# A change to a kernel

A Trainium2 kernel in raw Bass. Each change is traced through the code before it is run; then its result is given, and at the end why.

## The inputs

From the reference program:

~~~python
D_MODEL = 1024
BATCH = 1
SEQ = 512
DEPTH = 1
DEC_BATCH = 8
DEC_SEQ = 4
PAST_LEN = 4096
PAGE_SIZE = 128
D_MIX = D_MODEL
D_MLSTM = D_MIX // 2
MH = 4
DH = D_MLSTM // MH
D_S5 = D_MIX // 4
S5_CH = 16
S5_G = D_S5 // S5_CH
S5_P = 64
D_CONV = D_MIX - D_MLSTM - D_S5
CONV_W = 3
D_FF = ((8 * D_MODEL // 3 + 127) // 128) * 128
CHUNK = 64
EPS = 1e-6
SPLIT_SIZES = (D_MLSTM, D_MLSTM, D_MLSTM, D_MLSTM, MH, MH, D_S5, D_CONV, D_CONV, D_CONV)
PROJ_W = sum(SPLIT_SIZES)
kernel_name = "hymba_style_mlstm_s5_shortconv_macaron"
_drawn_inputs = setup_inputs
def setup_inputs(seed: int = 0) -> dict:
    key = jax.random.key(seed)
    ks = jax.random.split(key, 32)
    f32 = jnp.float32
    nrm = lambda k, shp, s: jax.random.normal(k, shp, f32) * s
    L = DEPTH
    a_im = jnp.broadcast_to(jnp.pi * jnp.arange(S5_P, dtype=f32), (L, S5_G, S5_P))
    fg_base = jnp.broadcast_to(jnp.linspace(3.0, 6.0, MH, dtype=f32), (L, MH))
    return {
        "x_prompt": nrm(ks[0], (BATCH, SEQ, D_MODEL), 1.0),
        "x_sample": nrm(ks[1], (DEC_BATCH, DEC_SEQ, D_MODEL), 1.0),
        "state_mlstm_C": nrm(ks[2], (L, DEC_BATCH, MH, DH, DH), 0.1),
        "state_mlstm_n": nrm(ks[3], (L, DEC_BATCH, MH, DH), 0.1),
        "state_mlstm_m": nrm(ks[4], (L, DEC_BATCH, MH), 0.5),
        "state_s5_re": nrm(ks[5], (L, DEC_BATCH, S5_G, S5_P), 0.5),
        "state_s5_im": nrm(ks[6], (L, DEC_BATCH, S5_G, S5_P), 0.5),
        "state_conv": nrm(ks[7], (L, DEC_BATCH, CONV_W - 1, D_CONV), 1.0),
        "ffn1_w1": nrm(ks[8], (L, D_MODEL, D_FF), D_MODEL ** -0.5),
        "ffn1_w3": nrm(ks[9], (L, D_MODEL, D_FF), D_MODEL ** -0.5),
        "ffn1_w2": nrm(ks[10], (L, D_FF, D_MODEL), D_FF ** -0.5),
        "ffn2_w1": nrm(ks[11], (L, D_MODEL, D_FF), D_MODEL ** -0.5),
        "ffn2_w3": nrm(ks[12], (L, D_MODEL, D_FF), D_MODEL ** -0.5),
        "ffn2_w2": nrm(ks[13], (L, D_FF, D_MODEL), D_FF ** -0.5),
        "norm_g": 1.0 + nrm(ks[14], (L, 6, D_MODEL), 0.02),
        "w_in": nrm(ks[15], (L, D_MODEL, PROJ_W), D_MODEL ** -0.5),
        "ig_bias": nrm(ks[16], (L, MH), 0.1),
        "fg_bias": fg_base + nrm(ks[17], (L, MH), 0.1),
        "s5_a_re": -0.5 + nrm(ks[18], (L, S5_G, S5_P), 0.01),
        "s5_a_im": a_im + nrm(ks[19], (L, S5_G, S5_P), 0.01),
        "s5_log_dt": jax.random.uniform(ks[20], (L, S5_G), f32, math.log(0.001), math.log(0.1)),
        "s5_b_re": nrm(ks[21], (L, S5_G, S5_P, S5_CH), (2 * S5_CH) ** -0.5),
        "s5_b_im": nrm(ks[22], (L, S5_G, S5_P, S5_CH), (2 * S5_CH) ** -0.5),
        "s5_c_re": nrm(ks[23], (L, S5_G, S5_CH, S5_P), (2 * S5_P) ** -0.5),
        "s5_c_im": nrm(ks[24], (L, S5_G, S5_CH, S5_P), (2 * S5_P) ** -0.5),
        "s5_d": nrm(ks[25], (L, D_S5), 1.0),
        "w_glu": nrm(ks[26], (L, D_S5, D_S5), D_S5 ** -0.5),
        "conv_w": nrm(ks[27], (L, CONV_W, D_CONV), CONV_W ** -0.5),
        "mix_g": 1.0 + nrm(ks[28], (L, D_MIX), 0.02),
        "w_out": nrm(ks[29], (L, D_MIX, D_MODEL), D_MIX ** -0.5),
    }
def setup_inputs(seed=0):
    import zlib
    import numpy as np
    out = dict(_drawn_inputs(seed))
    spreads = {}
    factors = {}
    for name, (base, spread) in spreads.items():
        noise = np.random.default_rng([zlib.crc32(name.encode()), seed]).standard_normal(out[name].shape)
        drawn = base * np.exp(spread * noise) if base else spread * noise
        out[name] = __import__('jax').numpy.asarray(drawn.astype(out[name].dtype))
    for name, factor in factors.items():
        out[name] = (out[name] * factor).astype(out[name].dtype)
    return out
~~~

## The kernel

This version passes the check below. Parts that the changes do not touch are left out, as marked.

~~~python
from contextlib import ExitStack
import numpy as np
import concourse.bass as bass
from concourse import mybir
F32 = mybir.dt.float32
F32R = mybir.dt.float32r
I32 = mybir.dt.int32
ALU = mybir.AluOpType
ACT = mybir.ActivationFunctionType
P = 128
D_MODEL, SEQ, DEC_BATCH, DEC_SEQ = 1024, 512, 8, 4
MH, DH, S5_G, S5_P, S5_CH, D_CONV, CONV_W = 4, 128, 16, 64, 16, 256, 3
D_FF = 2816
EPS = 1e-6
TS = DEC_BATCH * DEC_SEQ
T = SEQ + TS
HALF = T // 2
KD = D_MODEL // P
FT = D_FF // P
PARTS = (8, 8, 6)
assert sum(PARTS) == FT
UNIT = KD * P
NT = SEQ // P
NTT = NT + 1
LAST = T - P
SJ = S5_G * S5_P // P
CH = SEQ // 2
WBLK = [sum(SEQ - P * i for i in range(j)) for j in range(NT + 1)]
# ... lines 29 to 31 left out
M_GATE, M_U, M_Q, M_K, M_V, M_CG, M_HC, M_BG, M_O, M_END = 0, 1, 3, 7, 11, 15, 17, 19, 21, 25
FFN_UNITS = 2 * FT + KD * len(PARTS)
MIX_BASE = FFN_UNITS
OUT_BASE = MIX_BASE + M_END
FFN2_BASE = OUT_BASE + KD
PRM = {}
# ... lines 38 to 55 left out
def build(nc, A):
    with ExitStack() as ctx:
# ... lines 58 to 64 left out
        def sem(name):
            return ctx.enter_context(nc.semaphore(name))
        ps = ctx.enter_context(nc.psum_tensor("ps", [P, 8, 512], F32))
        psf = ps[:].rearrange("p b c -> p (b c)")
        x = sb("x", [P, KD, T])
        xh = sb("xh", [P, KD, T], F32R)
        xl = sb("xl", [P, KD, T], F32R)
# ... lines 72 to 74 left out
        act_t = sb("act_t", [P, 2, T])
        dve_t = sb("dve_t", [P, 2, T])
# ... lines 77 to 84 left out
        stat = sb("stat", [P, 64])
# ... lines 86 to 101 left out
        ut = mix("ut", 2, T)
# ... lines 103 to 110 left out
        cg = mix("cg", 2, T)
        zp = mix("zp", 2, SEQ + 2)
        zs = mix("zs", 2, DEC_BATCH, DEC_SEQ + 2)
        gl = mix("gl", 2, T)
        mbc_at = arena_at + 4 * used[0]
        mbc = mix("mbc", MH, T)
# ... lines 117 to 130 left out
        cst2 = sb("cst2", [P, NCST2], at=cg_at)
        sel, tpos = cst2[:, 0:MH * P], cst2[:, MH * P:]
# ... lines 133 to 138 stand in the diff
        vw = sb("vw", [P, 2, NT, P + 1], at=y_at + 4 * 3072)
        qs = sb("qs", [P, TS], at=y_at + 4 * 4104)
# ... lines 141 to 147 left out
        prm_ = {n: prm[:, a:b] for n, (a, b) in PRM.items()}
        cst_ = {n: cst[:, a:b] for n, (a, b) in CST.items()}
        ident, ones = cst_["ident"], cst_["ones"]
        norm_g = prm_["norm_g"].rearrange("p (n k) -> p n k", n=6)
# ... lines 152 to 154 left out
        h0 = prm_["h0"].rearrange("p (r j b) -> p r j b", r=2, j=SJ)
        conv0 = prm_["conv0"].rearrange("p (c b w) -> p c b w", c=2, w=2)
# ... lines 157 to 162 stand in the diff
            return t.rearrange("p (a c) -> p a c", a=2)
        def pair(b):
# ... lines 165 to 170 stand in the diff
        hi_done = sem("hi_done")
        split_done = sem("split_done")
        unit_used = sem("unit_used")
        xf_ready = sem("xf_ready")
        xh_ready = sem("xh_ready")
        xl_ready = sem("xl_ready")
        a_ready = sem("a_ready")
        bc_evac = sem("bc_evac")
# ... lines 179 to 185 left out
        xsq_ready = sem("xsq_ready")
        xsq_used = sem("xsq_used")
        xacc_ready = sem("xacc_ready")
        x_new = sem("x_new")
        stat_done = sem("stat_done")
        var_ready = sem("var_ready")
        std_ready = sem("std_ready")
        rcol_ready = sem("rcol_ready")
        bc_done = sem("bc_done")
# ... lines 195 to 197 left out
        x_in = [sem(f"x_in{i}") for i in range(4)]
# ... lines 199 to 205 left out
        e_sin = sem("e_sin")
# ... lines 207 to 212 stand in the diff
        bu_s = sem("bu_s")
        bus_evac = sem("bus_evac")
        hs_ready = sem("hs_ready")
        mb_done = sem("mb_done")
        mb_evac = sem("mb_evac")
# ... lines 218 to 227 left out
        glu_sig = sem("glu_sig")
        outb_ready = sem("outb_ready")
        conv_used = sem("conv_used")
        outc_ready = sem("outc_ready")
        nat_done = sem("nat_done")
        nat_evac = sem("nat_evac")
        d_ready = sem("d_ready")
        w_exp = sem("w_exp")
        w_ready = sem("w_ready")
        sc_done = sem("sc_done")
        p_ready = sem("p_ready")
# ... lines 239 to 252 left out
        def _(spe):
# ... lines 254 to 282 left out
            spe.dma_start(prm[:, gains.stop:], A["prm"][:, gains.stop:]).then_inc(prm_in, 16)
            spe.dma_start(cst2[:], A["cst2"]).then_inc(prm_in, 16)
            ffn(0, 0)
            for i in range(M_END):
# ... lines 287 to 293 stand in the diff
                    spe.wait_ge(prod_ready, SJ)
                    spe.dma_start(cs[:], A["cT"]).then_inc(cs_in, 16)
                    spe.wait_ge(s5_out, 1)
# ... lines 297 to 319 left out
        def _(act):
# ... lines 321 to 345 left out
            def ffn(f, u0, hb, yb, qb, before, inputs):
                prev = before
                for p, n in enumerate(PARTS):
# ... lines 349 to 365 left out
                        split(u0 + 3, (u0 + 1) % 2, half(3))
# ... lines 367 to 373 stand in the diff
                        for c in range(4):
# ... lines 375 to 397 left out
                    yb += KD
# ... lines 399 to 409 stand in the diff
                wait()
                if n >= 2:
                    act.wait_ge(xsq_used, n - 1)
                nc.scalar.activation(act_t[:, n % 2], src, ACT.Square).then_inc(xsq_ready, 1)
            def hi_part(kk):
                e = cnt["xs"]
                cnt["xs"] += 1
# ... lines 417 to 441 stand in the diff
                    act.wait_ge(split_done, 2)
                    sqrt_table()
                act.wait_ge(x_in[kk // 2], 16)
# ... lines 445 to 451 left out
# ... lines 452 to 503 stand in the diff
            def weights(h):
                act.wait_ge(d_ready, h + 1)
                nc.scalar.activation(wgt[:, h, 0:WBLK[NT]], wgt[:, h, 0:WBLK[NT]], ACT.Exp, scale=-1.0).then_inc(w_exp, 1)
                nc.scalar.activation(wgt[0:TS, h, WBLK[NT]:], wgt[0:TS, h, WBLK[NT]:], ACT.Exp, scale=-1.0).then_inc(w_exp, 1)
            def natural(h):
# ... lines 509 to 512 left out
                nc.scalar.copy(vn[:, h], ps[:, 5, :].rearrange("p (a d) -> p a d", a=NT)).then_inc(nat_evac, 1)
            for s in range(2, M_END + 2):
                if s < M_END:
                    mix_split(s)
# ... lines 517 to 524 stand in the diff
                        nc.scalar.copy(bus[:, :, g::4], ps[:, 4 + g, 0:4 * TS].rearrange("p (r j t) -> p r j t", r=2, t=TS))\
                            .then_inc(bus_evac, 1)
# ... lines 527 to 533 stand in the diff
                    nc.scalar.copy(sbc[:], sv[:, 1]).then_inc(mb_evac, 1)
                    nc.scalar.copy(cols[:, 0:52], ps[:, 5, 0:52]).then_inc(mb_evac, 1)
                    nc.scalar.copy(cols[0:TS, 52:60], ps[0:TS, 5, 52:60]).then_inc(mb_evac, 1)
# ... lines 537 to 546 left out
            for m in range(2):
                act.wait_ge(glu_done, m + 1)
                act.wait_ge(conv_used, 4)
                nc.scalar.activation(halves(act_t[:, m]), pair(6 if m == 0 else 4), ACT.Sigmoid).then_inc(glu_sig, 1)
# ... lines 551 to 566 stand in the diff
                    hi_part(3 + h)
                if h < MH:
                    square(mbc[:, h], lambda: act.wait_ge(hso_ready, h + 1))
# ... lines 570 to 586 left out
        def _(dve):
            V = nc.vector
            chain = [0]
            def link(ins):
                chain[0] += 1
                ins.then_inc(dve_chain, 1)
                dve.wait_ge(dve_chain, chain[0])
# ... lines 594 to 624 left out
            def ffn(f, u0, hb, yb, qb, before, inputs, between=lambda p, n: None):
                prev = before
                for p, n in enumerate(PARTS):
# ... lines 628 to 672 left out
                    prev = [lambda yb=yb, p=p, last=last, u1=u1: down_evac(6, 0, yb, qb, u1 + 6, p, last, 0),
                            lambda yb=yb, p=p, last=last, u1=u1: down_evac(7, 1, yb, qb, u1 + 7, p, last, 2)]
                    u0 = u1 + KD
# ... lines 676 to 688 stand in the diff
                V.tensor_tensor(xl[:, kk], dve_t[:, e % 2], xh[:, kk].bitcast(F32), ALU.subtract).then_inc(xl_ready, 1)
            def scaled(tiles):
                last = None
                for kk, write in tiles:
                    e = cnt["xs"]
                    cnt["xs"] += 1
                    if e >= 2:
                        dve.wait_ge(xh_ready, e - 1)
                        dve.wait_ge(xl_ready, e - 1)
                    write(dve_t[:, e % 2])
                    if last:
# ... lines 700 to 712 stand in the diff
                                       ALU.subtract).then_inc(xl_ready, 1)
                cnt["xs"] += 1
            def token_scale(bank, width, at):
                n = cnt["norm"]
                cnt["norm"] += 1
                dve.wait_ge(stat_done, n + 1)
# ... lines 719 to 725 stand in the diff
            def ffn_scale(bank):
                n = cnt["norm"]
                cnt["norm"] += 1
                dve.wait_ge(stat_done, n + 1)
# ... lines 730 to 737 stand in the diff
                scale()
                bc = psf[:, 4 * 512:4 * 512 + T]
                for kk in range(KD + 1):
                    if kk < KD:
                        note(V.tensor_tensor(y[:, kk], y[:, kk], bc, ALU.mult))
                        done = chain[0]
                    if kk:
                        dve.wait_ge(dve_chain, before)
                        V.scalar_tensor_tensor(x[:, kk - 1], y[:, kk - 1], gpost[:, g, kk - 1:kk], x[:, kk - 1],
                                               ALU.mult, ALU.add).then_inc(x_new, 1)
                    if kk > 1:
                        after_x(kk - 2)
                    before = done
                after_x(KD - 1)
# ... lines 752 to 813 left out
            lo_part(MIX_BASE, MIX_BASE % 2)
# ... lines 815 to 835 stand in the diff
                    step(V.tensor_tensor(row(R_G), row(R_G), row(R_B), ALU.subtract))
                    step(V.tensor_copy(row(R_GM), row(R_G)))
# ... lines 838 to 842 left out
                    step(V.tensor_tensor(bt(R_GM), bt(R_G), bt(R_M)[:, :, DEC_SEQ - 1:].to_broadcast([MH, DEC_BATCH, DEC_SEQ]),
                                         ALU.subtract))
# ... lines 845 to 850 stand in the diff
                e_im = ei[:, j].unsqueeze(1).to_broadcast([P, 2, CH])
                if j == 0:
                    dve.wait_ge(f_ready, 1)
                else:
                    dve.wait_ge(xrot_ready, 2 * j)
                two = lambda t: t.rearrange("p (a c) -> p a c", a=2)
                xr, xi = two(ps[:, 4, :]), two(ps[:, 5, :])
                for n, (a, b) in enumerate(((xr, e_re), (xi, e_im), (xi, e_re), (xr, e_im))):
                    V.tensor_tensor(two(rot[:, n]), a, b, ALU.mult).then_inc(rot_ready, 1)
            def s5_scan(j):
# ... lines 861 to 888 left out
            def exponents(h):
# ... lines 890 to 899 left out
# ... lines 900 to 906 stand in the diff
                note(V.tensor_tensor(zp[:, c, 2:], cg[:, c, 0:SEQ], act_t[:, c, 0:SEQ], ALU.mult))
# ... lines 908 to 919 left out
# ... lines 920 to 926 stand in the diff
                V.memset(stat[:, 54:55], 0.0).then_inc(outc_ready, 1)
# ... lines 928 to 940 stand in the diff
                if s == 22:
                    dve.wait_ge(ys_done, SJ)
# ... lines 943 to 954 left out
                if s in (M_BG + 2, M_BG + 3):
                    conv_out(s - M_BG - 2)
# ... lines 957 to 977 stand in the diff
# ... lines 978 to 983 left out
            def add_memory(h, half):
# ... lines 985 to 987 left out
                dst = cs[:, h, b0:b0 + 4]
                V.tensor_tensor(dst, ps[:, 7, :].rearrange("p (b d) -> p b d", b=4), dst, ALU.add).then_inc(cps_used, 1)
            sample_q(0)
            for h in range(MH + 1):
# ... lines 992 to 999 left out
                if h >= 1:
                    n = cnt["norm"]
                    cnt["norm"] += 1
                    dve.wait_ge(stat_done, n + 1)
                    link(V.tensor_tensor(stat[:, 0:NTT], ps[:, 6, 0:NTT], stat[:, 40:40 + NTT], ALU.mult))
                    V.tensor_scalar(stat[:, 0:NTT], stat[:, 0:NTT], 1.0 / DH, EPS, ALU.mult, ALU.add).then_inc(var_ready, 1)
                if h < MH:
# ... lines 1007 to 1018 stand in the diff
# ... lines 1019 to 1058 left out
            def link(ins):
                chain[0] += 1
                ins.then_inc(pool_chain, 1)
                pool.wait_ge(pool_chain, chain[0])
# ... lines 1063 to 1230 left out
        def _(pe):
            mm = nc.tensor.matmul
            cnt = {"norm": 0, "sq": 0, "post": 0, "bc": 0, "acc": 0}
            def unit(par, bank, n, a_hi, a_lo, wait_k=None):
                for kk in range(n):
                    if wait_k:
                        wait_k(kk)
                    for i, (w, a) in enumerate(((wh, a_hi), (wh, a_lo), (wl, a_hi))):
                        for s in range(2):
                            last = mm(ps[:, bank + s, 0:HALF], w[par][:, kk * P:(kk + 1) * P],
                                      a[:, kk, s * HALF:(s + 1) * HALF], start=(kk == 0 and i == 0),
                                      stop=(kk == n - 1 and i == 2))
                last.then_inc(unit_used, 1)
            def ffn(u0, hb, yb, e0):
# ... lines 1245 to 1249 left out
                for p, n in enumerate(PARTS):
                    if p == 0:
                        up(u0, hb, 0, lambda kk: pe.wait_ge(xl_ready, e0 + kk + 1))
# ... lines 1253 to 1259 stand in the diff
                    with pe.Fori(1 if p == 0 else 0, n // 2) as i:
# ... lines 1261 to 1270 left out
                                 (lambda kk: pe.wait_ge(h_lo, hb + kk + 1)) if c == 0 else None)
# ... lines 1272 to 1281 stand in the diff
                pe.wait_ge(xsq_ready, cnt["sq"] + 1)
                token_sums(act_t[:, cnt["sq"] % 2], bank, i == 0, i == n - 1).then_inc(xsq_used, 1)
                cnt["sq"] += 1
# ... lines 1285 to 1319 stand in the diff
                ins.then_inc(mb_done, 1)
            def gate_turn():
                pe.wait_ge(mb_evac, 1)
                for r, src in enumerate((R_M, R_F)):
                    for h in range(MH):
                        at = (r * MH + h) * TS
# ... lines 1326 to 1331 left out
                for a in range(NTT):
                    lo = P * a if a < NT else LAST
# ... lines 1334 to 1343 left out
            def bu(j):
                if j == 0:
                    pe.wait_ge(mb_evac, 5)
                else:
                    pe.wait_ge(rot_ready, 4 * j)
                a = slice(32 * (j % 4), 32 * (j % 4) + 32)
                for bank, mat in ((4, "re"), (5, "im")):
                    ins = mm(ps[:, bank, :], bbd[mat][a, j // 4, :], ut[a, j // 4, 0:SEQ], start=True, stop=True)
                ins.then_inc(bu_done, 1)
            def s5_y(j):
                pe.wait_ge(hst_ready, j + 1)
                a = slice(32 * (j % 4), 32 * (j % 4) + 32)
                for r in range(2):
                    ins = mm(ps[a, 6 + j // 4, :], cbd[:, r, j, :], hst[:, r], start=(r == 0), stop=(r == 1))
                ins.then_inc(ys_done, 1)
            def s5_y_sample():
                pe.wait_ge(hs_ready, 1)
                pe.wait_ge(rot_ready, 4 * SJ)
                for j in range(SJ):
                    a = slice(32 * (j % 4), 32 * (j % 4) + 32)
                    for r in range(2):
                        ins = mm(ps[a, 4, (j // 4) * TS:(j // 4 + 1) * TS], cbd[:, 2 + r, j, :], hs[:, r, j],
                                 start=(r == 0), stop=(r == 1))
                ins.then_inc(yss_done, 1)
            def turn(h):
# ... lines 1369 to 1372 left out
                    nc.tensor.transpose(ps[:, 4, a * P:(a + 1) * P], k[:, h, a * P:(a + 1) * P], ident)
# ... lines 1374 to 1390 stand in the diff
            for m in range(2):
# ... lines 1392 to 1394 left out
                bank = 6 if m == 0 else 4
                wg = prm_["w_glu"].rearrange("p (k c) -> p k c", k=2)
                for kk in range(2):
                    for s in range(2):
                        ins = mm(ps[:, bank + s, 0:HALF], wg[:, kk, m * P:(m + 1) * P], gl[:, kk, s * HALF:(s + 1) * HALF],
                                 start=(kk == 0), stop=(kk == 1))
                ins.then_inc(glu_done, 1)
            pe.wait_ge(glu_sig, 1)
            for h in range(MH):
                nc.tensor.transpose(ps[0:TS, 6, h * P:(h + 1) * P], k[:, h, SEQ:], ident)
# ... lines 1405 to 1429 stand in the diff
                        c = slice(b * DEC_SEQ, (b + 1) * DEC_SEQ)
                        ins = mm(ps[:, 5, c], cs[:, h, b], qs[:, c], start=(b == 0), stop=False, skip_group_check=True)
                    ins.then_inc(inter_done, 1)
                    pe.wait_ge(st_evac, h)
                    pe.wait_ge(vw_ready, h + 1)
# ... lines 1435 to 1448 stand in the diff
                    own = wgt[0:TS, h, WBLK[NT]:]
                    mm(ps[:, 5, 0:TS], sn[0:TS, 1, h], own[:, P - TS:], start=False, stop=True, skip_group_check=True)
                    for a in range(NT):
                        for jb in range(a + 1):
                            at = WBLK[jb] + P * (a - jb)
                            mm(ps[:, 5, TS + a:TS + a + 1], wgt[:, h, at:at + P], ones, start=False, stop=(jb == a),
                               skip_group_check=True)
# ... lines 1456 to 1463 stand in the diff
                        mm(ps[:, 7, 0:P + 1], kn[:, h, a], vw[:, h % 2, a], start=(a == 0), stop=(a == NT - 1))
                    mm(ps[:, 7, P + 8:P + 8 + DEC_BATCH], sn[0:TS, 0, h], wkm[0:TS, h], start=True, stop=True)\
                        .then_inc(st_done, 1)
            for m in range(KD):
# ... lines 1468 to 1477 stand in the diff
    return w.reshape(rows, P, cols, P).transpose(2, 1, 0, 3).reshape(cols, P, rows * P)
# ... lines 1479 to 1514 left out
    at = np.cumsum([0, dm, dm, dm, dm, MH, MH, 256, 256, 256, 256])
# ... lines 1516 to 1573 left out
~~~

## The check

Each version is built for the chip and then run in the instruction-level simulator with its race detector on. The run must end, and the outputs must be finite and agree with the reference within bounds. A version can fail by a data race, a semaphore race, a deadlock, NaN or inf, wrong values, a read of memory that it has not written, or a refusal by the build. The simulator fills memory that was never written with NaN and refuses most reads of bytes that still belong to an earlier tile.

## Change 1, to the kernel above

~~~diff
--- before.py
+++ after.py
@@ -133,6 +133,7 @@
         acc = sb("acc", [P, T], at=mbc_at)
         bcs = sb("bcs", [P, T], at=mbc_at + 4 * T)
         pst = sb("pst", [P, MH, P + 1], at=hs_at)
+        msc = dve_t[:, 0]
         rows = sb("rows", [P, 8, T], at=y_at)
         kn = sb("kn", [P, MH, NT, P], at=y_at)
         sn = sb("sn", [P, 2, MH, P], at=y_at + 4 * 2048)
@@ -157,6 +158,7 @@
         n0 = prm_["n0"].rearrange("p (h b) -> p h b", h=MH)
         m0 = prm_["m0"][0:MH, :]
         R_G, R_F, R_E, R_B, R_GM, R_M, R_KEEP, R_BND = range(8)
+        S5_STEP = (11, 12, 13, 14, 16, 17, 18, 19)
         R_IN = 24
         LRE, DT, THETA, MAG, FF, FHI, FLO, IDEN, AR, AI, FRE, FIM, S0, S1, S2, S3, S4, S5 = range(18)
         def halves(t):
@@ -165,6 +167,8 @@
             return ps[:, b:b + 2, 0:HALF]
         def row(r, a=0, b=T):
             return rows[0:MH, r, a:b]
+        def cols_of(at, norms=1):
+            return stat[:, at:at + 8 * norms].rearrange("p (n c) -> p n c", n=norms)[:, :, 0:NTT]
         def starts(ap):
             return ap[:, SEQ:T:DEC_SEQ]
         raw_full = [sem(f"raw_full{i}") for i in range(2)]
@@ -207,6 +211,7 @@
         e_ready = sem("e_ready")
         f_ready = sem("f_ready")
         t_evac = sem("t_evac")
+        o_ready = sem("o_ready")
         ga = sem("ga")
         gv = sem("gv")
         masks_ready = sem("masks_ready")
@@ -287,7 +292,7 @@
                 u = MIX_BASE + i
                 load(u, u % 2, A["win"][i])
                 if i == 9:
-                    spe.wait_ge(gv, 13)
+                    spe.wait_ge(gv, 14)
                     spe.dma_start(A["o_m"], row(R_E, SEQ - 1, T)).then_inc(m_out, 16)
                 if i == 22:
                     spe.wait_ge(hst_ready, SJ)
@@ -367,7 +372,7 @@
                     else:
                         root()
                         split(u0 + 3, (u0 + 1) % 2, half(3))
-                        scales_out()
+                        scales_out(bcs[:])
                         silu(hb, 0)
                     hidden_hi(hb, 0, 0)
                     with act.Fori(1, n // 2) as i:
@@ -399,11 +404,11 @@
                 return prev
             def sqrt_table():
                 nc.scalar.activation(stat[0:1, 62:63], stat[0:1, 62:63], ACT.Sqrt)
-            def root(w=NTT):
+            def root(norms=1):
                 n = cnt["norm"]
                 cnt["norm"] += 1
                 act.wait_ge(var_ready, n + 1)
-                nc.scalar.activation(stat[:, 8:8 + w], stat[:, 0:w], ACT.Sqrt).then_inc(std_ready, 1)
+                nc.scalar.activation(cols_of(16, norms), cols_of(0, norms), ACT.Sqrt).then_inc(std_ready, 1)
             def square(src, wait):
                 n = cnt["sq"]
                 cnt["sq"] += 1
@@ -417,25 +422,16 @@
                 cnt["xf"] += 1
                 act.wait_ge(xf_ready, cnt["xf"])
                 nc.scalar.copy(xh[:, kk], dve_t[:, e % 2]).then_inc(xh_ready, 1)
-            def pre_norm(n_x):
-                for kk in range(KD):
-                    if n_x is None:
-                        square(x[:, kk], lambda: act.wait_ge(x_in[kk // 2], 16))
-                    else:
-                        square(x[:, kk], lambda: act.wait_ge(x_new, n_x + kk + 1))
-                root()
-                for kk in range(KD):
-                    hi_part(kk)
             def inputs(g, ready):
                 for kk in range(KD):
                     ready(kk)
                     nc.scalar.activation(xh[:, kk], x[:, kk], ACT.Copy, scale=norm_g[:, g, kk:kk + 1]).then_inc(xh_ready, 1)
                     cnt["xs"] += 1
                     square(x[:, kk], lambda: None)
-            def scales_out():
+            def scales_out(dst):
                 cnt["bc"] += 1
                 act.wait_ge(bc_done, cnt["norm"])
-                nc.scalar.copy(bcs[:], psf[:, 6 * 512:6 * 512 + T]).then_inc(bc_evac, 1)
+                nc.scalar.copy(dst, psf[:, 6 * 512:6 * 512 + T]).then_inc(bc_evac, 1)
             def x_loaded(kk):
                 if kk == 0:
                     act.wait_ge(gain_in, 16)
@@ -452,52 +448,18 @@
             tail[1]()
             mix_split(1)
             root()
-            pre_norm(0)
-            def evac(i, dst, func=ACT.Copy, scale=1.0):
-                act.wait_ge(unit_used, MIX_BASE + i + 3)
-                b = 2 * (i % 2)
-                nc.scalar.activation(halves(dst), pair(b), func, scale=scale).then_inc(t_evac, 1)
-            def tile(i):
-                if i == M_GATE:
-                    act.wait_ge(unit_used, MIX_BASE + 3)
-                    act.wait_ge(x_new, KD)
-                    nc.scalar.activation(halves(row(R_G)), ps[0:MH, 0:2, 0:HALF], ACT.Identity,
-                                         bias=prm_["gate_b"][0:MH, 0:1]).then_inc(ga, 1)
-                    nc.scalar.copy(halves(row(R_F)), ps[32:32 + MH, 0:2, 0:HALF]).then_inc(ga, 1)
-                    act.wait_ge(ga, 2)
-                    nc.scalar.copy(stat[0:1, 63:64], stat[0:1, 0:1]).then_inc(t_evac, 1)
-                elif i < M_Q:
-                    evac(i, ut[:, i - M_U])
-                elif i < M_K:
-                    evac(i, q[:, i - M_Q])
-                elif i < M_V:
-                    evac(i, k[:, i - M_K], scale=DH ** -0.5)
-                elif i < M_CG:
-                    if i == M_V:
-                        act.wait_ge(hs_ready, 1)
-                    evac(i, v[:, i - M_V])
-                elif i < M_HC:
-                    evac(i, cg[:, i - M_CG])
-                elif i < M_O:
-                    n = i - M_HC
-                    if n >= 2:
-                        act.wait_ge(conv_used, n - 1)
-                    evac(i, act_t[:, n % 2])
-                else:
-                    h = i - M_O
-                    act.wait_ge(d_ready, MH)
-                    evac(i, mbc[:, h], ACT.Sigmoid)
+            inputs(2, lambda kk: act.wait_ge(x_new, kk + 1))
             def gates(s):
-                if s == 3:
-                    act.wait_ge(gv, 1)
-                    nc.scalar.activation(row(R_E), row(R_F), ACT.Abs).then_inc(ga, 1)
-                    act.wait_ge(ga, 3)
-                    nc.scalar.activation(row(R_E), row(R_E), ACT.Exp, scale=-1.0).then_inc(ga, 1)
                 if s == 4:
                     act.wait_ge(gv, 2)
+                    nc.scalar.activation(row(R_E), row(R_F), ACT.Abs).then_inc(ga, 1)
+                    act.wait_ge(ga, 1)
+                    nc.scalar.activation(row(R_E), row(R_E), ACT.Exp, scale=-1.0).then_inc(ga, 1)
+                if s == 5:
+                    act.wait_ge(gv, 3)
                     nc.scalar.activation(row(R_E), row(R_E), ACT.Ln).then_inc(ga, 1)
-                if s == 5:
-                    act.wait_ge(gv, 13)
+                if s == 6:
+                    act.wait_ge(gv, 14)
                     nc.scalar.activation(row(R_GM), row(R_GM), ACT.Exp).then_inc(ga, 1)
                     nc.scalar.activation(row(R_B), row(R_E), ACT.Exp, scale=-1.0).then_inc(ga, 1)
                     nc.scalar.activation(row(R_F, SEQ), row(R_F, SEQ), ACT.Exp).then_inc(ga, 1)
@@ -517,8 +479,14 @@
                 else:
                     u = OUT_BASE + s - M_END
                     split(u, u % 2, u // 2)
-                tile(s - 2)
+                if s == 2:
+                    root()
+                    scales_out(msc)
                 gates(s)
+                if s - 2 >= M_O:
+                    act.wait_ge(t_evac, s - 1)
+                    o_h = mbc[:, s - 2 - M_O]
+                    nc.scalar.activation(o_h, o_h, ACT.Sigmoid).then_inc(o_ready, 1)
                 if s == 6:
                     act.wait_ge(bu_s, 1)
                     for g in range(4):
@@ -527,7 +495,7 @@
                 if s == 8:
                     act.wait_ge(mb_done, 1)
                     nc.scalar.copy(mbc[:, :, 0:SEQ], ps[:, 4:8, :]).then_inc(mb_evac, 1)
-                if s == 10:
+                if s == 9:
                     act.wait_ge(mb_done, 2)
                     sv = ps[:, 4, 0:2 * MH * TS].rearrange("p (r h t) -> p r h t", r=2, h=MH)
                     nc.scalar.copy(mbc[:, :, SEQ:T], sv[:, 0]).then_inc(mb_evac, 1)
@@ -551,16 +519,14 @@
             act.wait_ge(nat_done, MH + 1)
             nc.scalar.copy(sn[0:TS, 0], ps[0:TS, 6, :].rearrange("p (h d) -> p h d", h=MH)).then_inc(nat_evac, 1)
             nc.scalar.copy(sn[0:TS, 1], ps[0:TS, 7, :].rearrange("p (h d) -> p h d", h=MH)).then_inc(nat_evac, 1)
-            for c in range(2):
-                square(cg[:, c], lambda: act.wait_ge(outb_ready, 2))
-            root()
-            for c in range(2):
-                hi_part(c)
-            for c in range(2):
-                square(gl[:, c], lambda: None)
-            root()
-            for c in range(2):
-                hi_part(2 + c)
+            act.wait_ge(outb_ready, 2)
+            act.wait_ge(outc_ready, 2)
+            for n, t in enumerate((cg, gl)):
+                for c in range(2):
+                    square(t[:, c], lambda: None)
+            root(2)
+            for kk in range(4):
+                hi_part(kk)
             for h in range(MH + 1):
                 if h >= 1:
                     root()
@@ -676,13 +642,14 @@
                     hb += n
                     yb += KD
                 return prev
-            def scale_col(bank, width):
+            def scale_col(bank, width, norms=1):
                 n = cnt["norm"]
                 cnt["norm"] += 1
                 dve.wait_ge(stat_done, n + 1)
-                V.tensor_scalar(stat[:, 0:NTT], ps[:, bank, 0:NTT], 1.0 / width, EPS, ALU.mult, ALU.add).then_inc(var_ready, 1)
+                sums = ps[:, bank, 0:8 * norms].rearrange("p (n c) -> p n c", n=norms)[:, :, 0:NTT]
+                V.tensor_scalar(cols_of(0, norms), sums, 1.0 / width, EPS, ALU.mult, ALU.add).then_inc(var_ready, 1)
                 dve.wait_ge(std_ready, n + 1)
-                V.reciprocal(stat[:, 16:16 + NTT], stat[:, 8:8 + NTT]).then_inc(rcol_ready, 1)
+                V.reciprocal(cols_of(16, norms), cols_of(16, norms)).then_inc(rcol_ready, 1)
                 dve.wait_ge(bc_done, n + 1)
             def lo_of(kk, e):
                 dve.wait_ge(xh_ready, e + 1)
@@ -700,13 +667,6 @@
                         lo_of(*last)
                     last = (kk, e)
                 lo_of(*last)
-            def pre_norm(g):
-                scale_col(3, D_MODEL)
-                bc = psf[:, 6 * 512:6 * 512 + T]
-                def write(kk):
-                    return lambda out: V.scalar_tensor_tensor(out, x[:, kk], norm_g[:, g, kk:kk + 1], bc, ALU.mult,
-                                                              ALU.mult).then_inc(xf_ready, 1)
-                scaled([(kk, write(kk)) for kk in range(KD)])
             def input_lo(g, kk):
                 dve.wait_ge(xh_ready, cnt["xs"] + 1)
                 V.scalar_tensor_tensor(xl[:, kk], x[:, kk], norm_g[:, g, kk:kk + 1], xh[:, kk].bitcast(F32), ALU.mult,
@@ -719,7 +679,7 @@
                 V.tensor_scalar(stat[:, 0:NTT], ps[:, bank, 0:NTT], 1.0 / width, EPS, ALU.mult, ALU.add).then_inc(var_ready, 1)
                 dve.wait_ge(std_ready, n + 1)
                 r_in = stat[:, at:at + NTT]
-                V.reciprocal(r_in, stat[:, 8:8 + NTT]).then_inc(rcol_ready, 1)
+                V.reciprocal(r_in, stat[:, 16:16 + NTT]).then_inc(rcol_ready, 1)
                 dve.wait_ge(rcol_ready, n + 1)
                 link(V.scalar_tensor_tensor(stat[:, at + 8:at + 8 + NTT], r_in, 1.0 / D_MODEL, r_in, ALU.mult, ALU.mult))
                 link(V.memset(acc[:], 0.0))
@@ -730,8 +690,8 @@
                 link(V.tensor_tensor(stat[:, 0:NTT], ps[:, bank, 0:NTT], stat[:, R_IN + 8:R_IN + 8 + NTT], ALU.mult))
                 V.tensor_scalar(stat[:, 0:NTT], stat[:, 0:NTT], 1.0, EPS, ALU.mult, ALU.add).then_inc(var_ready, 1)
                 dve.wait_ge(std_ready, n + 1)
-                link(V.reciprocal(stat[:, 8:8 + NTT], stat[:, 8:8 + NTT]))
-                V.tensor_tensor(stat[:, 16:16 + NTT], stat[:, 8:8 + NTT], stat[:, R_IN:R_IN + NTT], ALU.mult)\
+                link(V.reciprocal(stat[:, 16:16 + NTT], stat[:, 16:16 + NTT]))
+                V.tensor_tensor(stat[:, 16:16 + NTT], stat[:, 16:16 + NTT], stat[:, R_IN:R_IN + NTT], ALU.mult)\
                     .then_inc(rcol_ready, 1)
                 dve.wait_ge(bc_done, n + 1)
             def post_norm(g, scale, after_x=lambda kk: None):
@@ -815,21 +775,20 @@
             tail[0]()
             tail[1]()
             lo_part(MIX_BASE + 1, (MIX_BASE + 1) % 2)
-            post_norm(0, lambda: ffn_scale(6))
-            pre_norm(2)
+            post_norm(0, lambda: ffn_scale(6), lambda kk: input_lo(2, kk))
             def gate(s):
                 def step(ins):
                     gate.n += 1
                     ins.then_inc(gv, 1)
                     dve.wait_ge(gv, gate.n)
-                if s == 2:
+                if s == 3:
+                    step(V.tensor_scalar(row(R_G), row(R_G), prm_["gate_b"][0:MH, 0:1], None, ALU.add))
+                    step(V.tensor_scalar(row(R_F), row(R_F), prm_["gate_b"][0:MH, 1:2], None, ALU.add))
+                if s == 4:
                     dve.wait_ge(ga, 2)
-                    step(V.tensor_scalar(row(R_F), row(R_F), prm_["gate_b"][0:MH, 1:2], None, ALU.add))
-                if s == 3:
-                    dve.wait_ge(ga, 4)
                     step(V.tensor_scalar(row(R_E), row(R_E), 1.0, None, ALU.add))
-                if s == 4:
-                    dve.wait_ge(ga, 5)
+                if s == 5:
+                    dve.wait_ge(ga, 3)
                     dve.wait_ge(masks_ready, 4)
                     step(V.scalar_tensor_tensor(row(R_F), row(R_F), 0.0, row(R_E), ALU.min, ALU.subtract))
                     step(V.tensor_tensor_scan(row(R_B), row(R_KEEP), row(R_F), 0.0, ALU.mult, ALU.add))
@@ -845,6 +804,35 @@
                     step(V.tensor_tensor(row(R_E), row(R_B), row(R_M), ALU.add))
                     step(V.tensor_tensor(bt(R_F), m0.unsqueeze(2).to_broadcast([MH, DEC_BATCH, DEC_SEQ]), bt(R_M), ALU.subtract))
             gate.n = 0
+            def evac(i):
+                dve.wait_ge(unit_used, MIX_BASE + i + 3)
+                def take(dst, factor=1.0):
+                    b = 4 if i == 2 else 2 * (i % 2)
+                    V.scalar_tensor_tensor(halves(dst), pair(b), factor, halves(msc), ALU.mult, ALU.mult).then_inc(t_evac, 1)
+                if i == M_GATE:
+                    dve.wait_ge(bc_evac, cnt["bc"])
+                    for a, r in ((0, R_G), (32, R_F)):
+                        link(V.tensor_tensor(halves(row(r)), ps[a:a + MH, 0:2, 0:HALF], halves(msc[a:a + MH]), ALU.mult))
+                    V.memset(stat[:, 53:54], 0.0).then_inc(t_evac, 1)
+                elif i < M_Q:
+                    take(ut[:, i - M_U])
+                elif i < M_K:
+                    take(q[:, i - M_Q])
+                elif i < M_V:
+                    take(k[:, i - M_K], DH ** -0.5)
+                elif i < M_CG:
+                    if i == M_V:
+                        dve.wait_ge(hs_ready, 1)
+                    take(v[:, i - M_V])
+                elif i < M_HC:
+                    if i == M_CG:
+                        dve.wait_ge(mb_evac, 5)
+                    take(cg[:, i - M_CG])
+                elif i < M_O:
+                    take(act_t[:, (i - M_HC) % 2])
+                else:
+                    take(mbc[:, i - M_O])
+                dve.wait_ge(t_evac, i + 1)
             def s5_in(j):
                 dve.wait_ge(bu_done, j + 1)
                 e_re = er[:, j].unsqueeze(1).to_broadcast([P, 2, CH])
@@ -900,7 +888,6 @@
                 settle()
                 V.memset(stat[:, 52:53], 0.0).then_inc(d_ready, 1)
             def conv_in(c):
-                dve.wait_ge(t_evac, M_HC + c + 1)
                 if c == 0:
                     note(V.memset(zp[:, :, 0:2], 0.0))
                     note(V.tensor_copy(zs[:, :, :, 0:2], conv0))
@@ -920,7 +907,6 @@
                 settle()
                 V.memset(stat[:, 53:54], 0.0).then_inc(conv_used, 1)
             def conv_out(c):
-                dve.wait_ge(t_evac, M_BG + c + 1)
                 note(V.tensor_tensor(cg[:, c], cg[:, c], act_t[:, c], ALU.mult))
                 settle()
                 V.memset(stat[:, 53:54], 0.0).then_inc(conv_used, 1)
@@ -928,13 +914,18 @@
             for s in range(2, M_END + 2):
                 u = MIX_BASE + s
                 lo_part(u, u % 2)
+                if s == 2:
+                    token_scale(7, D_MODEL, 16)
+                    cnt["bc"] += 1
+                if s == 3:
+                    evac(0)
+                if s >= 3:
+                    evac(s - 2)
                 gate(s)
-                if 12 <= s <= 19:
-                    if s > 12:
-                        s5_scan(s - 13)
-                    s5_in(s - 12)
-                if s == 20:
-                    s5_scan(SJ - 1)
+                if s - 1 in S5_STEP:
+                    s5_scan(S5_STEP.index(s - 1))
+                if s in S5_STEP:
+                    s5_in(S5_STEP.index(s))
                 if s == 21:
                     exponents(0)
                     exponents(1)
@@ -957,21 +948,23 @@
             for m in range(2):
                 dve.wait_ge(glu_sig, 2)
                 V.tensor_tensor(gl[:, m], gl[:, m], act_t[:, m], ALU.mult).then_inc(outb_ready, 1)
-            def cat_tile(src, kk, bank, g):
+            def cat_tile(src, kk, bank, g, sample_at=8):
                 def write(out):
                     V.scalar_tensor_tensor(out[:, 0:SEQ], src[:, 0:SEQ], g, ps[:, bank, :], ALU.mult, ALU.mult).then_inc(dve_chain, 1)
                     chain[0] += 1
-                    V.scalar_tensor_tensor(out[:, SEQ:T], src[:, SEQ:T], g, ps[:, 6, 8:8 + TS], ALU.mult, ALU.mult)\
+                    V.scalar_tensor_tensor(out[:, SEQ:T], src[:, SEQ:T], g, ps[:, 6, sample_at:sample_at + TS], ALU.mult, ALU.mult)\
                      .then_inc(dve_chain, 1)
                     chain[0] += 1
                     settle()
                     V.memset(stat[:, 55:56], 0.0).then_inc(xf_ready, 1)
                 return (kk, write)
             mix_g = prm_["mix_g"]
-            scale_col(6, D_CONV)
-            scaled([cat_tile(cg[:, c], c, 3, mix_g[:, c:c + 1]) for c in range(2)])
-            scale_col(6, D_CONV)
-            scaled([cat_tile(gl[:, c], 2 + c, 3, mix_g[:, 2 + c:3 + c]) for c in range(2)])
+            for n in range(2):
+                dve.wait_ge(xsq_ready, 3 * KD + 2 * n + 2)
+                V.tensor_tensor(dve_t[:, n], act_t[:, 0], act_t[:, 1], ALU.add).then_inc(xsq_used, 2)
+            scale_col(6, D_CONV, 2)
+            scaled([cat_tile(cg[:, c], c, 3, mix_g[:, c:c + 1], 32) for c in range(2)] +
+                   [cat_tile(gl[:, c], 2 + c, 4, mix_g[:, 2 + c:3 + c], 64) for c in range(2)])
             def sample_q(h):
                 if h == 0:
                     link(V.memset(prodn[:], 0.0))
@@ -1007,12 +1000,13 @@
                     add_memory(h, 0)
                 if h >= 1:
                     dve.wait_ge(std_ready, n + 1)
-                    link(V.reciprocal(stat[:, 8:8 + NTT], stat[:, 8:8 + NTT]))
-                    V.tensor_tensor(stat[:, 16:16 + NTT], stat[:, 8:8 + NTT], stat[:, 32:32 + NTT], ALU.mult)\
+                    link(V.reciprocal(stat[:, 16:16 + NTT], stat[:, 16:16 + NTT]))
+                    V.tensor_tensor(stat[:, 16:16 + NTT], stat[:, 16:16 + NTT], stat[:, 32:32 + NTT], ALU.mult)\
                      .then_inc(rcol_ready, 1)
                 if h < MH:
                     add_memory(h, 1)
                     dve.wait_ge(num_done, h + 1)
+                    dve.wait_ge(o_ready, h + 1)
                     note(V.tensor_tensor(mbc[:, h, 0:SEQ], ps[:, 3 + h % 2, :], mbc[:, h, 0:SEQ], ALU.mult))
                     note(V.tensor_tensor(mbc[:, h, SEQ:], ps[:, 5, 0:TS], mbc[:, h, SEQ:], ALU.mult))
                     note(V.tensor_copy(stat[:, 24:24 + NTT], ps[:, 5, TS:TS + NTT]))
@@ -1253,7 +1247,7 @@
                         up(u0, hb, 1)
                         input_sums(7)
                         up(u0, hb, 2)
-                        spread(R_IN, 6, 7, 0)
+                        spread(R_IN, 6, 7, 0).then_inc(bc_done, 1)
                         cnt["bc"] += 1
                         pe.wait_ge(bc_evac, cnt["bc"])
                         up(u0, hb, 3)
@@ -1272,10 +1266,10 @@
                     u0 += KD
                     hb += n
                     yb += KD
-            def token_sums(src, bank, first, last):
+            def token_sums(src, bank, first, last, at=0):
                 for c in range(NTT):
                     lo = P * c if c < NT else LAST
-                    ins = mm(ps[:, bank, c:c + 1], src[:, lo:lo + P], ones, start=(first and c == 0), stop=last,
+                    ins = mm(ps[:, bank, at + c:at + c + 1], src[:, lo:lo + P], ones, start=(first and c == 0), stop=last,
                              skip_group_check=True)
                 return ins
             def squares(i, n, bank):
@@ -1285,35 +1279,31 @@
                 if i == n - 1:
                     mm(ps[:, bank, NTT:NTT + 1], ident, ones, start=False, stop=True, skip_group_check=True)\
                         .then_inc(stat_done, 1)
-            def spread(col, bank, bank_s, col_s):
-                n = cnt["norm"]
-                cnt["norm"] += 1
-                pe.wait_ge(rcol_ready, n + 1)
+            def spread(col, bank, bank_s, col_s, more=False):
+                if not more:
+                    cnt["norm"] += 1
+                    pe.wait_ge(rcol_ready, cnt["norm"])
                 for c in range(NTT):
                     w = P if c < NT else TS
                     out = ps[:, bank, P * c:P * c + P] if c < NT else ps[:, bank_s, col_s:col_s + TS]
                     ins = mm(out, stat[:, col + c:col + 1 + c].to_broadcast([P, P]), ident[:, P - w:P], start=True, stop=True)
-                ins.then_inc(bc_done, 1)
+                return ins
             def input_sums(bank):
                 cnt["acc"] += 1
                 pe.wait_ge(xacc_ready, cnt["acc"])
                 token_sums(acc, bank, True, True).then_inc(stat_done, 1)
                 cnt["sq"] += KD
-            def pre_norm():
-                input_sums(3)
-                spread(16, 6, 7, 0)
             def post_norm():
                 cnt["post"] += KD
                 pe.wait_ge(ysq_used, cnt["post"] + 2)
                 token_sums(acc, 6, True, True).then_inc(stat_done, 1)
-                spread(16, 4, 5, 0)
+                spread(16, 4, 5, 0).then_inc(bc_done, 1)
             pe.wait_ge(cst_in, 16)
             ffn(0, 0, 0, 0)
             post_norm()
-            pre_norm()
             def gate_spread():
-                pe.wait_ge(gv, 13)
-                pe.wait_ge(ga, 8)
+                pe.wait_ge(gv, 14)
+                pe.wait_ge(ga, 6)
                 pe.wait_ge(bus_evac, 4)
                 for h in range(MH):
                     ins = mm(ps[:, 4 + h, :], sel[0:MH, h * P:(h + 1) * P], row(R_M, 0, SEQ), start=True, stop=True)
@@ -1374,17 +1364,21 @@
                 for a in range(NT):
                     ins = nc.tensor.transpose(ps[:, 5, a * P:(a + 1) * P], v[:, h, a * P:(a + 1) * P], ident)
                 ins.then_inc(nat_done, 1)
-            after = {4: [sample_bu], 6: [gate_spread], 8: [gate_turn], 21: [lambda: s5_y_sample()],
+            after = {4: [sample_bu], 6: [gate_spread], 7: [gate_turn], 21: [lambda: s5_y_sample()],
                      22: [lambda: turn(0)], 23: [lambda: turn(1)], 24: [lambda: turn(2)]}
             for j in range(SJ):
-                after.setdefault(10 + j, []).append(lambda j=j: bu(j))
-                after.setdefault(13 + j, []).append(lambda j=j: s5_y(j))
+                after.setdefault(S5_STEP[j] - 2, []).append(lambda j=j: bu(j))
+                after.setdefault(S5_STEP[j] + 1, []).append(lambda j=j: s5_y(j))
             for i in range(M_END):
                 u = MIX_BASE + i
                 pe.wait_ge(split_done, u + 3)
-                if i >= 2:
+                if i > 2:
                     pe.wait_ge(t_evac, i - 1)
-                unit(u % 2, 2 * (i % 2), KD, xh, xl, (lambda kk: pe.wait_ge(xl_ready, KD + kk + 1)) if i == 0 else None)
+                if i == 2:
+                    input_sums(7)
+                    unit(u % 2, 4, KD, xh, xl, lambda kk: spread(16, 6, 7, 0).then_inc(bc_done, 1) if kk == 3 else None)
+                else:
+                    unit(u % 2, 2 * (i % 2), KD, xh, xl, (lambda kk: pe.wait_ge(xl_ready, KD + kk + 1)) if i == 0 else None)
                 for f in after.get(i, ()):
                     f()
             pe.wait_ge(gelu_ready, 1)
@@ -1405,25 +1399,27 @@
             for h in range(MH):
                 ins = nc.tensor.transpose(ps[0:TS, 7, h * P:(h + 1) * P], v[:, h, SEQ:], ident)
             ins.then_inc(nat_done, 1)
+            def scores(h):
+                if h:
+                    pe.wait_ge(p_ready, h)
+                for jb in range(NT):
+                    at = (0, 512, 1024, 1280)[jb]
+                    mm(psf[:, at:at + SEQ - P * jb], k[:, h, P * jb:P * jb + P], q[:, h, P * jb:SEQ], start=True, stop=True)
+                mm(ps[0:TS, 1, 384:512], k[:, h, SEQ:], q[:, h, LAST:T], start=True, stop=True).then_inc(sc_done, 1)
+            pe.wait_ge(t_evac, M_END)
+            scores(0)
+            pe.wait_ge(glu_sig, 2)
             pe.wait_ge(nat_evac, 2 * MH + 2)
-            for c in range(2):
-                squares(c, 2, 6)
-            spread(16, 3, 6, 8)
-            pe.wait_ge(xf_ready, KD + 2)
-            for c in range(2):
-                squares(c, 2, 6)
-            spread(16, 3, 6, 8)
-            pe.wait_ge(t_evac, M_END)
-            pe.wait_ge(glu_sig, 2)
+            for n in range(2):
+                cnt["sq"] += 2
+                pe.wait_ge(xsq_used, cnt["sq"])
+                ins = token_sums(dve_t[:, n], 6, n == 0, True, 8 * n)
+            ins.then_inc(stat_done, 1)
+            spread(16, 3, 6, 32)
+            spread(24, 4, 6, 64, more=True).then_inc(bc_done, 1)
             pe.wait_ge(cs_in, 16)
             for h in range(MH + 1):
                 if h < MH:
-                    if h:
-                        pe.wait_ge(p_ready, h)
-                    for jb in range(NT):
-                        at = (0, 512, 1024, 1280)[jb]
-                        mm(psf[:, at:at + SEQ - P * jb], k[:, h, P * jb:P * jb + P], q[:, h, P * jb:SEQ], start=True, stop=True)
-                    mm(ps[0:TS, 1, 384:512], k[:, h, SEQ:], q[:, h, LAST:T], start=True, stop=True).then_inc(sc_done, 1)
                     pe.wait_ge(hso_ready, h)
                     pe.wait_ge(qs_ready, h + 1)
                     for b in range(DEC_BATCH):
@@ -1435,14 +1431,14 @@
                     mm(ps[:, 7, :], sn[0:TS, 0, h], vbig[0:TS, 0:4].rearrange("p b d -> p (b d)"), start=True, stop=True)\
                         .then_inc(cps_done, 1)
                 if h:
-                    pe.wait_ge(xf_ready, KD + 4 + h - 1)
+                    pe.wait_ge(xf_ready, 4 + h - 1)
                     squares(0, 1, 6)
                 if h < MH:
                     pe.wait_ge(cps_used, 2 * h + 1)
                     mm(ps[:, 7, :], sn[0:TS, 0, h], vbig[0:TS, 4:8].rearrange("p b d -> p (b d)"), start=True, stop=True)\
                         .then_inc(cps_done, 1)
                     pe.wait_ge(p_ready, h + 1)
-                    pe.wait_ge(xf_ready, KD + 4 + max(h - 1, 0))
+                    pe.wait_ge(xf_ready, 4 + max(h - 1, 0))
                     for jb in range(NT):
                         mm(ps[:, 3 + h % 2, P * jb:], vn[:, h, jb], wgt[:, h, WBLK[jb]:WBLK[jb + 1]], start=(jb == 0),
                            stop=(jb == NT - 1), skip_group_check=True)
@@ -1456,8 +1452,10 @@
                     mm(ps[:, 5, TS + NT:TS + NTT], own, ones[0:TS], start=False, stop=False, skip_group_check=True)
                     mm(ps[:, 5, TS + NT:TS + NTT], prodn[:], ones, start=False, stop=True, skip_group_check=True)\
                         .then_inc(num_done, 1)
+                    if h < MH - 1:
+                        scores(h + 1)
                 if h:
-                    spread(16, 3 + (h - 1) % 2, 6, 8)
+                    spread(16, 3 + (h - 1) % 2, 6, 8).then_inc(bc_done, 1)
                 if h < MH:
                     pe.wait_ge(cps_used, 2 * h + 2)
                     for a in range(NT):
@@ -1468,10 +1466,11 @@
                 u = OUT_BASE + m
                 pe.wait_ge(split_done, u + 3)
                 if m == 0:
-                    pe.wait_ge(xf_ready, 2 * KD)
+                    pe.wait_ge(xf_ready, KD)
                 pe.wait_ge(y_evac, 24 + m + 1)
                 unit(u % 2, 2 * (m % 2), KD, xh, xl, (lambda kk: pe.wait_ge(xl_ready, 2 * KD + kk + 1)) if m == 0 else None)
             post_norm()
+            cnt["bc"] += 1
             ffn(FFN2_BASE, FT, 32, 3 * KD)
             post_norm()
 def _tiles(w, rows, cols):
~~~

### Trace

1. The hunks, in diff order.
- `msc = dve_t[:, 0]`, `S5_STEP`, `cols_of` and semaphore `o_ready` are new.
- The SP wait before the `o_m` store goes from `gv` 13 to 14.
- ACT `scales_out(dst)`; `root(norms)` now writes its result at stat column 16. `pre_norm`, `evac` and `tile` are removed, and `inputs(2, ...)` takes over.
- ACT gates move one step later. The bank evacuation for `mb_done` 2 moves from s=10 to s=9. Sigmoid of the o rows is separate. Four squares are followed by one `root(2)`.
- DVE `scale_col(norms)`, `token_scale` and `ffn_scale` use column 16. `pre_norm` is removed, and the gate steps are renumbered.
- DVE gets `evac`, S5 follows `S5_STEP`, and two adds of `act_t` into `dve_t` increment `xsq_used` by 2.
- PE: unit 2 uses banks 4 and 5, with the sums issued before it and the spread inside it. The S5 schedule changes, `scores` is hoisted, sums of `dve_t` go to bank 6, and `xf_ready` constants drop by KD.

2. Does the mixer input chain run? `post_norm(0, ..., lambda kk: input_lo(2, kk))` issues x[kk-1] and then `after_x(kk - 2)`. ACT waits `x_new` kk+1, writes xh[kk] and increments `xh_ready`. DVE waits that before writing xl[kk]. The x read is therefore ordered through ACT. `xl_ready` goes 8 to 16, and unit 0 waits KD+kk+1, which is 9 to 16. The counts meet.

3. Unit 2: is bank 4 or 5 still being read? `post_norm` put its spread there, and DVE read it before `input_lo(7)`. Unit 0 waits `xl_ready` 16, which is after those reads. At i=2 `input_sums(7)` feeds `token_scale(7, D_MODEL, 16)`, which DVE reaches right after `lo_part` of unit 2. The spread at kk=3 waits `rcol_ready` 3. Its increments are the ffn token scale, `ffn_scale` and this one, so 3. ACT `scales_out(msc)` waits `bc_done` 3, and the third spread gives it. No cycle here.

4. Unit evacuation. DVE s=3 does `evac(0)` and `evac(1)`, giving `t_evac` 2, which PE i=3 waits for. At s=4 `evac(2)` gives 3, which PE i=4 waits for before `sample_bu` uses banks 4 to 7. At s=26 `evac(24)` gives 25 = M_END. `bc_evac` is 2 on ACT; the DVE initial count is unseen, but one ffn use plus one gives 2. Each instruction has one PSUM tensor and one SBUF tensor, and the gate pair has both inputs starting at the same partition (0 or 32). The operands are legal.

5. Gates. `gv` is 2 at s=3, 1 at s=4 and the former 11 at s=5, so 14. `ga` is 2 at s=4, 1 at s=5 and 3 at s=6, so 6. ACT waits 2, 3, 14; DVE waits 2, 3; PE waits 14 and 6. All can be reached, each by work of an earlier or equal step on the other queue.

6. Moved turns and S5. PE `gate_turn` after i=7 waits `mb_evac` 1 from ACT s=8, whose `mb_done` 1 came after i=6. ACT s=9 brings `mb_evac` to 5, and `bu(0)` after i=9 waits 5. For j=3 the `bu` is after i=12, `s5_in` is at s=14, the scan is at s=15 and `s5_y` is after i=15. For j=4 these are 14, 16, 17, 17. For j=7 they are 17, 19, 20, 20. The distances equal the former ones, and DVE s=22 waits `ys_done` 8. Pool's lines are left out.

7. The o rows. `take(mbc[:, h])` at s=23 to 26 replaces a write that waited `d_ready` 4. `exponents(0)` and `(1)` run on DVE at s=21; the calls for heads 2 and 3 are in omitted lines. ACT waits `t_evac` s-1, which is i+1, and `o_ready` h+1 gates the later DVE multiply. The printed lines close this for heads 0 and 1.

8. Stat columns. `root(2)` reads columns 0-4 and 8-12 and writes 16-20 and 24-28. PE spreads 16 and 24. DVE waits `bc_done` in `scale_col` before the h loop writes column 24. PE sums at 0 and 8 have a single start at column 0. In the Trainium skill's PSUM page that start clears the bits of the whole bank, and a matmul without it overwrites where a bit is clear. So the second group lands correctly.

9. The new semaphore use for the branch norms: does `dve.wait_ge(xsq_ready, 3 * KD + 2 * n + 2)` have its increments? For n=0 it wants 26. `xsq_ready` is incremented in ACT `square`, once a call. Calls before the tail are 8 in the ffn1 `inputs` and 8 in `inputs(2, ...)`, so 16. That is 2*KD.

10. Could the ffn hold another 8 squares in omitted lines? The PE count tests this. `input_sums` does `cnt["sq"] += KD`, and is called once in `ffn` and once in the mixer, so 16. `post_norm` uses `cnt["post"]` and `ysq_used`, and does not touch `sq`. In the passing version `squares` waited `xsq_ready` at `cnt["sq"] + 1`, so 17. Had the true count been 24, that wait would have been met before the cg square was made. The new PE line `pe.wait_ge(xsq_used, cnt["sq"])` wants 18 and DVE adds 2, which again means a base of 16. The 24 fits the `xl_ready` base of ffn2, not this place.

11. Following the tail. ACT square n=16 waits `xsq_used` 15 and n=17 waits 16; Pool's earlier consumption gives both. `xsq_ready` becomes 18. Square n=18 waits `xsq_used` 17. Only the DVE add can supply it, `.then_inc(xsq_used, 2)`, and that add stands behind the wait for 26. PE, after `scores(0)`, waits `xsq_used` 18 as well.

12. Can something else raise `xsq_ready` to 26? The next squares, gl, the four heads and ffn2's inputs, all sit behind n=18 on ACT's queue. ACT waits for DVE and DVE for ACT, with the value at 18. With 2*KD the wait would have been 18 and the chain would have run. This is certain on every schedule.

13. Remaining places. `scores(0)` writes banks 0 to 3 after `t_evac` 25, so units 23 and 24 have been read. `scores(h + 1)` waits `p_ready` h+1, which PE already waited for in the same turn. Spread 24 takes bank 4 after `glu_sig` 2, and the transposes there have been evacuated by `nat_evac` 10. `xf_ready` has lost exactly the KD of `pre_norm`, and the final wait of KD is 4 + 4. No other failure was found that comes earlier.

14. Weighing. The mixer part up to s=26 balances in the printed lines, with Pool and some `exponents` calls unseen. The wait for 26 against a reachable 18 comes at the branch norms and stops ACT, DVE and PE. The forecast is a deadlock. The doubt left is a hidden source of 8 squares, which the PE counts speak against.

Verdict before the run: it deadlocks (chance of passing: 9 in 100).

### Result

The version deadlocked.

~~~text
DeadlockException: Deadlock detected!
simulate(): machine quiescent with 59 timeline(s) still parked — deadlock:
  core 0 I-1228: parked on SemWait { wait: SyncWait { sync_type: semaphore, id: 118, ant_name: Some("xsq_used"), wait_mode: sem_ge_imm, wait_value: Some(17), wait_reg: None }, receive_overhead_ns: 8 }
  core 0 I-2894: parked on SemWait { wait: SyncWait { sync_type: semaphore, id: 117, ant_name: Some("xsq_ready"), wait_mode: sem_ge_imm, wait_value: Some(26), wait_reg: None }, receive_overhead_ns: 11 }
  core 0 I-362: parked on SemWait { wait: SyncWait { sync_type: semaphore, id: 179, ant_name: Some("cps_used"), wait_mode: sem_ge_imm, wait_value: Some(2), wait_reg: None }, receive_overhead_ns: 0 }
  core 0 I-4225: parked on SemWait { wait: SyncWait { sync_type: semaphore, id: 175, ant_name: Some("inter_done"), wait_mode: sem_ge_imm, wait_value: Some(1), wait_reg: None }, receive_overhead_ns: 35 }
[cut]
~~~

## Trying a fix

Step 11 found this fault: ACT is parked on `xsq_used` 17 before square n=18, while DVE is parked on `xsq_ready` 26, which steps 9 and 12 show stopping at 18. The base is 2 * KD, so the wait must ask for 18, then 20.

~~~diff
--- before.py
+++ after.py
@@ -961,5 +961,5 @@
             mix_g = prm_["mix_g"]
             for n in range(2):
-                dve.wait_ge(xsq_ready, 3 * KD + 2 * n + 2)
+                dve.wait_ge(xsq_ready, 2 * KD + 2 * n + 2)
                 V.tensor_tensor(dve_t[:, n], act_t[:, 0], act_t[:, 1], ALU.add).then_inc(xsq_used, 2)
             scale_col(6, D_CONV, 2)
~~~

With 2 * KD the first add waits for 18, which ACT reaches, and its increment of 2 lifts `xsq_used` to 18, so squares 18 and 19 follow and the second add meets 20. PE then waits for 18 and 20. The waits for `xsq_used` in the head loop continue at 20. The remaining risk is a second fault behind the deadlock: the hoisted `scores`, the two spreads, or an order in left-out lines. Steps 13 found none in print. Chance of passing: 82 in 100.

The patched version passed the check.

The run confirms 18 and then 20, and the rest of the change passes with them; the patched version was not run on a chip. The patch cures the fault and gives up no overlap and no part of the change. One phrase of the forecast is false: "The waits for `xsq_used` in the head loop continue at 20". The first head's square is n=20, so its wait on `xsq_used` is for 19; the next waits for 20.

## Why change 1 failed

The rule comes from the code: a wait needs increments that are not queued behind it. Before the change DVE had no such wait here. PE consumed the branch squares through its own count, `cnt["sq"] + 1`, so no absolute constant had to match the base. A chip's engines would wait on the same semaphores, so it would hang too (not run).

The trace in hindsight. The forecast was right, and by the real cause. Steps 9, 11 and 12 decided it, and they hold.

Step 12 lists the gl squares among those behind n=18, but the first gl square is n=18 itself; the stop is the same. A detail of step 13 is false, without effect on the verdict: it says that `scores(0)` writes banks 0 to 3, but its matmuls end at column 1408 of `psf`, so they write banks 0 to 2 only. Step 10's doubt about 8 hidden squares is settled: ACT's wait value of 17 fixes n at 18. Step 11 rested on left-out Pool lines for `xsq_used` 15 and 16; the parked wait for 17 fits that. Steps 4, 6 and 7 also leaned on unseen lines (the DVE `bc` base, Pool, `exponents` for heads 2 and 3); the patched version, which keeps them and passes, shows no fault there in the simulator.

To carry over. When a change adds a wait with an absolute count on a semaphore that the kernel has already used, recount every earlier increment, and check that none of those still needed is held up by an increment which the waiting engine gives only after that wait.
